# Two-layer encoder with attention, convolution, retention and gated feed-forward blocks

A Trainium2 kernel in raw Bass, and a series of changes to it. Each change is traced through the code, then its result is given.

The kernel runs 512 tokens of width 1024 through two layers: attention beside a 31-tap convolution, then retention, each followed by a layer norm, a gated feed-forward block and another norm. Weights stream through the sync engine in numbered chunks; the scalar engine makes the high part of each chunk and VectorE or Pool the low part, and the tensor engine multiplies the split operands into eight PSUM banks. The engines are ordered only by counting semaphores, among them `lo_made` and `seam_lo_made` for split chunks, `part_made` and `chunk_used` for finished products, `gate_read` and `up_read` for freed banks, and `x_normed` for normalised halves of token tiles. Pool computes the reciprocal square roots and orders many of its own dependent instructions with `mine`, which raises `pool_own` and waits for the count kept in `own[0]`. Several loops run on the chip through `Fori`, so their awaited values are computed from the trip index.

## The inputs

The reference program's inputs, by name, type and shape:

~~~text
x: float32 [1, 512, 1024]
l0_w_in: float32 [1024, 1792]
l0_q_norm_g: float32 [64]
l0_k_norm_g: float32 [64]
l0_dw_w: float32 [31, 512]
l0_dw_b: float32 [512]
l0_conv_norm_g: float32 [512]
l0_conv_norm_b: float32 [512]
l0_w_out: float32 [1024, 1024]
l0_ln_mix_g: float32 [1024]
l0_ln_mix_b: float32 [1024]
l0_ffn_w_gate: float32 [1024, 2816]
l0_ffn_w_up: float32 [1024, 2816]
l0_ffn_w_down: float32 [2816, 1024]
l0_ln_ffn_g: float32 [1024]
l0_ln_ffn_b: float32 [1024]
l1_w_in: float32 [1024, 6144]
l1_log_decay_fwd: float32 [4]
l1_log_decay_bwd: float32 [4]
l1_ret_norm_g: float32 [2048]
l1_w_out: float32 [2048, 1024]
l1_ln_mix_g: float32 [1024]
l1_ln_mix_b: float32 [1024]
l1_ffn_w_gate: float32 [1024, 2816]
l1_ffn_w_up: float32 [1024, 2816]
l1_ffn_w_down: float32 [2816, 1024]
l1_ln_ffn_g: float32 [1024]
l1_ln_ffn_b: float32 [1024]
~~~

## The kernel

This version passes the check below. Parts that the changes do not touch are left out, as marked.

~~~python
from contextlib import ExitStack
import numpy as np
import concourse.bass as bass
from concourse import mybir
ALU = mybir.AluOpType
ACT = mybir.ActivationFunctionType
AX = mybir.AxisListType
F32 = mybir.dt.float32
F32R = mybir.dt.float32r
P = 128
SEQ = 512
D = 1024
TT = SEQ // P
KD = D // P
N = 512
HIDDEN = 2816
NH = HIDDEN // P
CHUNK = 2048
ALPHA = 4.0 ** 0.25
LN_EPS, RMS_EPS = 1e-5, 1e-6
GRID_W, THETA = 64, 10000.0
HEADS, KV, HD = 8, 2, 64
QK = (HEADS + KV) * HD
CT = 4
TAPS = 31
PAD = TAPS // 2
RH, RK, RV = 4, 256, 512
SPAN = 2 * SEQ - P
C_GLU = (0, 5)
C_KV = 2
C_Q = 3
# ... lines 32 to 34 left out
C_RET = C_DOWN0 + NH // 2
# ... lines 36 to 38 left out
N_CHUNKS = C_DOWN1 + NH // 2
SEAMS = (C_OUT0, C_FFN0, C_RET, C_FFN1)
SIDE_A, SIDE_B = (0, 1, 4, 5), (2, 3, 6, 7)
K_BANKS = (6, 7)
SCORE_BANKS, TURN_BANKS, OUT_BANKS, CONV_BANK, SPARE = (0, 1), (5, 2), (3, 6), 4, 7
BACK_BANKS = (4, 0, 1, 7)
BATCH = 4
BATCHES = -(-TAPS // BATCH)
STEPS = HEADS * TT
GROUP = 4
OUT_TO_FEATURES = (14, 22, 30)
CONV_TO_TOKENS = (23, 25, 27, 29)
CONV_TO_FEATURES = STEPS
LAST_STEP = STEPS + 4
FREE = 4
def build_encoder(nc, ins, out):
    ctx = ExitStack()
    with ctx:
# ... lines 57 to 101 left out
        KB = 1024
# ... lines 103 to 145 left out
        ps = ctx.enter_context(nc.psum_tensor("ps", [P, 8, N], F32))
        def f32(ap):
            return ap.bitcast(F32)
        def sem(name):
            return ctx.enter_context(nc.semaphore(name))
# ... lines 151 to 250 left out
        PM_RET = PM_DOWN0 + 3
# ... lines 252 to 255 left out
        def by_row_tile(w):
            return w.rearrange("(k p) n -> p k n", p=P)
# ... lines 258 to 270 left out
        def wait_split(eng, c):
            for n, seam in enumerate(SEAMS):
                if seam <= c < seam + 2:
                    eng.wait_ge(seam_lo_made, 2 * n + c - seam + 1)
                    return
            eng.wait_ge(lo_made, Chunk(c).lo)
        def load(eng, ch, src, looped=False):
            if looped:
                eng.wait_ge(lo_made, ch.lo - 2)
            elif ch.first >= 2:
                wait_split(eng, ch.first - 2)
            k, n = src.shape[1], src.shape[2]
            eng.dma_start(raw[ch.s][:].rearrange("p (k n) -> p k n", k=k), src)\
               .then_inc(raw_landed[ch.s], 16)
        def make_hi(act, ch):
# ... lines 286 to 288 left out
            act.activation(w_hi[ch.s][:], raw[ch.s][:], ACT.Copy).then_inc(hi_made, 1)
        def make_lo(eng, ch, made=lo_made):
            eng.wait_ge(hi_made, ch.c + 1)
            eng.tensor_tensor(w_lo[ch.s][:], raw[ch.s][:], f32(w_hi[ch.s][:]), ALU.subtract)\
               .then_inc(made, 1)
        def y_bank(q):
            return (6, 7, 4, 5)[q % 4] if q < 20 else q % 4
        block = ctx.enter_context(nc.Block())
        @block.sync
        def _(sp):
            def load_glu(p, part):
                col = A0 + 512 * part + 256 * p
                load(sp, Chunk(C_GLU[p] + part), W0[:, :, col:col + 256])
            for t in range(TT):
                sp.dma_start(x_tok[:, t, :], ins["x"][0, t * P:(t + 1) * P, :]).then_inc(x_landed[t], 16)
                if t % 2:
                    load_glu(0, t // 2)
            load(sp, Chunk(C_KV), W0[:, :, 512:768])
            for j in range(2):
                load(sp, Chunk(C_Q + j), W0[:, 4 * j:4 * j + 4, 0:512])
            for part in range(2):
                load_glu(1, part)
            for j in range(4):
                load(sp, Chunk(C_OUT0 + j), WO0[:, 2 * j:2 * j + 2, :])
            def norm_params(d, name):
                sp.dma_start(ln_gb[:, 0, :], ins[f"{name}_g"].partition_broadcast(P)).then_inc(gb_landed, 16)
                sp.dma_start(ln_gb[:, 1, :], ins[f"{name}_b"].partition_broadcast(P)).then_inc(gb_landed, 16)
            def ffn_loads(layer, c_ffn, c_down):
                for i in range(2):
                    for k, w in enumerate((gate_w[layer], up_w[layer])):
                        load(sp, Chunk(c_ffn + 2 * i + k), w[:, :, i * 256:i * 256 + 256])
                with sp.Fori(2, NH // 2) as i:
                    load(sp, Chunk(c_ffn, i), gate_w[layer][:, :, bass.ds(i * 256, 256)], looped=True)
                    load(sp, Chunk(c_ffn + 1, i), up_w[layer][:, :, bass.ds(i * 256, 256)], looped=True)
                for j in range(NH // 2):
                    if j == 2:
                        sp.wait_ge(x_normed, 8 * (2 * layer + 1))
                        norm_params(2 * layer + 1, f"l{layer}_ln_ffn")
                    load(sp, Chunk(c_down + j), down_w[layer][:, 2 * j:2 * j + 2, :])
            sp.wait_ge(conv_turned, TT)
            norm_params(0, "l0_ln_mix")
            ffn_loads(0, C_FFN0, C_DOWN0)
            for c in range(2):
                load(sp, Chunk(C_RET + c), W1[:, :, D * c:D * c + 256])
            sp.wait_ge(x_normed, 8 * 2)
            sp.dma_start(rope1[:], ins["rope1"]).then_inc(rope1_landed, 16)
            for h in range(RH):
                if h:
                    for c in range(2):
                        load(sp, Chunk(C_RET + c + 6 * h), W1[:, :, D * c + RK * h:D * c + RK * h + 256])
                for c in range(4):
                    col = 2 * D + RH * RV * (c // 2) + RV * h
                    load(sp, Chunk(C_RET + 2 + c + 6 * h), W1[:, 4 * (c % 2):4 * (c % 2) + 4, col:col + RV])
            for j in range(8):
                if j == 2:
                    sp.wait_ge(rot_made, 4 * RH)
                    norm_params(2, "l1_ln_mix")
                kt, col = 4 * (j % 4), N * (j // 4)
                load(sp, Chunk(C_OUT1 + j), WO1[:, kt:kt + 4, col:col + N])
            ffn_loads(1, C_FFN1, C_DOWN1)
            for t in range(TT):
                for half in range(2):
                    sp.wait_ge(x_normed, 8 * 3 + 2 * t + half + 1)
                    sp.dma_start(out[0, t * P:(t + 1) * P, N * half:N * half + N], x_tok[:, t, N * half:N * half + N])\
                        .then_inc(out_landed, 16)
            sp.wait_ge(out_landed, 16 * 2 * TT)
        @block.gpsimd
        def _(pool):
            own = [0]
            def mine(instruction):
                own[0] += 1
                instruction.then_inc(pool_own, 1)
                pool.wait_ge(pool_own, own[0])
            mine(nc.gpsimd.memset(ident[:], 0.0))
            mine(nc.gpsimd.affine_select(out=ident[:], in_=ident[:], compare_op=ALU.not_equal, fill=1.0,
                                         base=0, pattern=[[-1, P]], channel_multiplier=1))
            mine(nc.gpsimd.memset(minus_one[:], -1.0))
            nc.gpsimd.memset(minus_half[:], -0.5).then_inc(consts_made, 1)
            nc.gpsimd.memset(zpad[:], 0.0).then_inc(consts_made, 1)
            for z in (kT_hi, kT_lo):
                nc.gpsimd.memset(f32(z[:]), 0.0).then_inc(consts_made, 1)
            pool.wait_ge(par_landed, 16 * 6)
            for x in range(2):
                for out_half, (a, b) in enumerate(((0, 1), (1, 0))):
                    for in_half, table in enumerate((a, b)):
                        dims = slice(HD // 2 * in_half, HD // 2 * (in_half + 1))
                        nc.gpsimd.tensor_tensor(rope_gain[:, :, x, out_half, dims], rope0[:, :, table, :],
                                                qk_gain[:, x, dims].unsqueeze(1).broadcast_to([P, TT, HD // 2]), ALU.mult)\
                            .then_inc(rope_gain_made, 1)
            added = [0]
            def add_taps(count):
                for n in range(added[0], min(added[0] + count, TAPS - 1)):
                    pool.wait_ge(part_tapped, n + 2)
                    if n:
                        pool.wait_ge(part_added, n)
                    nc.gpsimd.tensor_tensor(acc[:, 1, :], acc[:, 1, :], tap_part[:, n % 4, :], ALU.add)\
                        .then_inc(part_added, 1)
                    added[0] += 1
            add_taps(6)
            for t in range(TT):
                pool.wait_ge(k_ms_made, t + 1)
                mine(nc.gpsimd.tensor_tensor(k_rstd[:, t, :], k_ms[:, t, :], minus_half[:, 0:KV], ALU.pow))
                pool.wait_ge(k_turn_made, 2 * t + 2)
                for copy in range(2):
                    nc.gpsimd.tensor_tensor(k_roped[:, t, :, copy, :], k_turned[:, t, :].rearrange("p (h d) -> p h d", d=HD),
                                            k_rstd[:, t, :].unsqueeze(2).broadcast_to([P, KV, HD]), ALU.mult)\
                        .then_inc(k_roped_made, 1)
            add_taps(20)
            for t in range(TT):
                pool.wait_ge(q_ms_made, t + 1)
                nc.gpsimd.tensor_tensor(q_scale[:, t, :], q_ms[:, t, :], minus_half[:, 0:HEADS], ALU.pow)\
                    .then_inc(q_scale_made, 1)
            add_taps(TAPS)
            def diagonals(b):
                first, count = BATCH * b, min(BATCH, TAPS - BATCH * b)
                if b >= 2:
                    pool.wait_ge(diag_lo_made, b - 1)
                nc.gpsimd.tensor_tensor(diag[:, b % 2, 0:count, :], ident[:].unsqueeze(1).broadcast_to([P, count, P]),
                                        conv_par[:, 3, first:first + count].unsqueeze(2).broadcast_to([P, count, P]),
# ... lines 408 to 410 left out
            def attention_step(s):
                b = s // 2
                if s % 2 == 0 and b < BATCHES:
                    count = min(BATCH, TAPS - BATCH * b)
                    pool.wait_ge(diag_hi_made, b + 1)
                    nc.gpsimd.tensor_tensor(diag_lo[:, b % 2, 0:count, :], diag[:, b % 2, 0:count, :],
                                            f32(diag_hi[:, b % 2, 0:count, :]), ALU.subtract).then_inc(diag_lo_made, 1)
                    if b + 2 < BATCHES:
                        diagonals(b + 2)
                if s >= 8 and s % GROUP == 0:
                    divide_outputs(s // GROUP - 2)
                if s in CONV_TO_TOKENS:
                    conv_rsqrt(CONV_TO_TOKENS.index(s))
                if s in (16, 20):
                    make_lo(pool, Chunk(C_OUT0 + (s - 16) // 4), seam_lo_made)
            def conv_rsqrt(t):
                pool.wait_ge(conv_var, t + 1)
                nc.gpsimd.tensor_tensor(rstd[:, t:t + 1], var_eps[:, t:t + 1], minus_half[:, 0:1], ALU.pow)\
                    .then_inc(conv_rstd, 1)
            def divide_outputs(n):
                t, steps = n // 2, slice(GROUP * n, GROUP * (n + 1))
                pool.wait_ge(o_copied, n + 1)
                if t >= 2 and n % 2 == 0:
                    pool.wait_ge(o_turned, t - 1)
                o = o_tok[:, t % 2, GROUP * HD * (n % 2):GROUP * HD * (n % 2 + 1)].rearrange("p (h d) -> p h d", d=HD)
                mine(nc.gpsimd.tensor_tensor(row_inv[:, steps], row_sum[:, steps], minus_one[:], ALU.pow))
                mine(nc.gpsimd.tensor_tensor(o, o_raw[n % 2][:, :, 0, :], o_raw[n % 2][:, :, 1, :], ALU.add))
                nc.gpsimd.tensor_tensor(o, o, row_inv[:, steps].unsqueeze(2).broadcast_to([P, GROUP, HD]), ALU.mult)\
                    .then_inc(o_divided, 1)
            for s in range(STEPS):
                attention_step(s)
            for n in (STEPS // GROUP - 2, STEPS // GROUP - 1):
                divide_outputs(n)
            def norm_rstd(d, t):
                pool.wait_ge(var_made, 4 * d + t + 1)
                mine(nc.gpsimd.tensor_scalar(var_eps[:, t:t + 1], var_eps[:, t:t + 1], LN_EPS, None, ALU.add))
                nc.gpsimd.tensor_tensor(rstd[:, t:t + 1], var_eps[:, t:t + 1], minus_half[:, 0:1], ALU.pow)\
                    .then_inc(rstd_made, 1)
            def seam(d, c):
                norm_rstd(d, 0)
                norm_rstd(d, 1)
                make_lo(pool, Chunk(c), seam_lo_made)
                norm_rstd(d, 2)
                make_lo(pool, Chunk(c + 1), seam_lo_made)
                norm_rstd(d, 3)
            seam(0, C_FFN0)
            seam(1, C_RET)
            pool.wait_ge(x_normed, 8 * 2)
            mine(nc.gpsimd.iota(mask[:], pattern=[[1, SPAN]], base=-(SEQ - P), channel_multiplier=-1,
                                allow_small_or_imprecise_dtypes=True))
            mine(nc.gpsimd.tensor_scalar(ahead[:], mask[:], 0.0, None, ALU.max))
            mine(nc.gpsimd.tensor_tensor(behind[:], ahead[:], mask[:], ALU.subtract))
            base = own[0]
            with pool.Fori(0, RH) as h:
                pool.wait_ge(ret_masked, 4 * h + FREE)
                nc.gpsimd.tensor_tensor(mask[:], ahead[:], decay[:, 0, bass.ds(h, 1)].broadcast_to([P, SPAN]), ALU.mult)\
                    .then_inc(pool_own, 1)
                nc.gpsimd.tensor_tensor(mask_b[:], behind[:], decay[:, 1, bass.ds(h, 1)].broadcast_to([P, SPAN]), ALU.mult)\
                    .then_inc(pool_own, 1)
                pool.wait_ge(pool_own, base + 2 * h + 2)
                nc.gpsimd.tensor_tensor(mask[:], mask[:], mask_b[:], ALU.add).then_inc(exponent_made, 1)
                for t in range(TT):
                    pool.wait_ge(o_var, 4 * h + t + 1)
                    nc.gpsimd.tensor_tensor(rstd[:, t:t + 1], var_eps[:, t:t + 1], minus_half[:, 0:1], ALU.pow)\
                        .then_inc(o_rstd, 1)
            own[0] = base + 2 * RH
            seam(2, C_FFN1)
            for t in range(TT):
                norm_rstd(3, t)
        @block.scalar
        def _(act):
            for dst, src in ((conv_par[:], ins["conv_par"]),
                             (qk_gain[:, 0, :], ins["l0_q_norm_g"].partition_broadcast(P)),
                             (qk_gain[:, 1, :], ins["l0_k_norm_g"].partition_broadcast(P)),
                             (rope0[:], ins["rope0"]),
                             (decay[:], ins["decay"].partition_broadcast(P)),
                             (ret_gain[:], ins["ret_gain"])):
                act.dma_start(dst, src).then_inc(par_landed, 16)
            def xT_tile_hi(stage, t):
                for half in range(2):
                    n = 8 * stage + 2 * t + half
                    act.wait_ge(turned, n + 1)
                    nc.scalar.activation(xT_hi[:, 4 * half:4 * half + 4, t * P:(t + 1) * P],
                                         ps[:, t + 4 * half, :].rearrange("p (k c) -> p k c", c=P), ACT.Copy)\
                        .then_inc(xT_hi_made, 1)
            act.preload_act_table(ACT.Sigmoid)
            for t in range(TT):
# ... lines 498 to 563 left out
            def z_tile_hi():
                act.wait_ge(z_made, 4)
                nc.scalar.activation(z_hi[:], zpad[:, 3, :], ACT.Copy).then_inc(z_hi_made, 1)
            def attention_step(s):
                if s < STEPS:
                    t, h = s // HEADS, s % HEADS
                    act.wait_ge(max_made, s + 1)
                    if s >= 3:
                        act.wait_ge(prob_turned, s - 2)
                    nc.scalar.activation(tmp[s % 3][:], ps[:, SCORE_BANKS[s % 2], :], ACT.Exp, bias=neg_max[:, s:s + 1],
                                         scale=q_scale[:, t, h:h + 1], accum_out=row_sum[:, s:s + 1]).then_inc(exp_made, 1)
                if s == 0:
                    z_tile_hi()
                u = s - 2
                if 0 <= u < STEPS:
                    act.wait_ge(prob_turned, u + 1)
                    if u >= 3:
                        act.wait_ge(head_done, u - 2)
                    nc.scalar.activation(probT_hi[:, u % 3, :], ps[:, TURN_BANKS[u % 2], :], ACT.Copy)\
                        .then_inc(probT_hi_made, 1)
                b = s // 2
                if s % 2 == 0 and b < BATCHES:
                    count = min(BATCH, TAPS - BATCH * b)
                    act.wait_ge(diag_made, b + 1)
                    if b >= 2:
                        act.wait_ge(diag_used, b - 1)
                    nc.scalar.activation(diag_hi[:, b % 2, 0:count, :], diag[:, b % 2, 0:count, :], ACT.Copy)\
                        .then_inc(diag_hi_made, 1)
                if s == 2 * BATCHES + 3:
                    act.wait_ge(diag_used, BATCHES)
                    nc.scalar.activation(acc[:, 3, :], ps[:, CONV_BANK, :], ACT.Identity, bias=conv_par[:, 3, TAPS:TAPS + 1])\
                        .then_inc(conv_copied, 1)
                if s in (15, 19):
                    make_hi(act, Chunk(C_OUT0 + (s - 15) // 4))
                if s >= 8 and s % GROUP == 0:
                    copy_outputs(s // GROUP - 2)
                if s in OUT_TO_FEATURES:
                    output_hi(OUT_TO_FEATURES.index(s))
                if s == CONV_TO_FEATURES:
                    act.preload_act_table(ACT.Silu)
                if s >= CONV_TO_FEATURES:
                    ct = s - CONV_TO_FEATURES
                    act.wait_ge(conv_back, ct + 1)
                    nc.scalar.activation(swished[:, ct, :], ps[:, BACK_BANKS[ct], :], ACT.Silu,
                                         bias=conv_par[:, ct, TAPS + 2:TAPS + 3],
                                         scale=conv_par[:, ct, TAPS + 1:TAPS + 2]).then_inc(silu_made, 1)
                    act.wait_ge(silu_made, ct + 1)
                    nc.scalar.activation(catT_hi[:, 4 + ct, :], swished[:, ct, :], ACT.Copy).then_inc(swish_hi_made, 1)
# ... lines 612 to 625 left out
            def variance(d, t):
                act.wait_ge(mean_made, 4 * d + t + 1)
                nc.scalar.activation(squares[:], x_tok[:, t, :], ACT.Square, bias=minus_mean[:, t:t + 1], scale=D ** -0.5,
                                     accum_out=var_eps[:, t:t + 1]).then_inc(var_made, 1)
                act.wait_ge(var_made, 4 * d + t + 1)
            def seam(d, c):
                variance(d, 0)
                variance(d, 1)
                make_hi(act, Chunk(c))
                xT_tile_hi(d + 1, 0)
                variance(d, 2)
                xT_tile_hi(d + 1, 1)
                make_hi(act, Chunk(c + 1))
                variance(d, 3)
                xT_tile_hi(d + 1, 2)
                xT_tile_hi(d + 1, 3)
            def swiglu(layer, c_ffn, c_down, pm):
                g0, f0 = NH * layer, (NH + 2) * layer
                with act.Fori(0, NH // 2) as i:
                    for m in range(2):
                        if m == 0:
                            act.wait_ge(part_made, pm + 2 * i + 1)
                        else:
                            make_hi(act, Chunk(c_ffn + 2, i))
                            act.wait_ge(chunk_used, c_ffn + 2 * i + 1)
                        act.wait_ge(up_read, f0 + 2 * i + m + 1)
                        nc.scalar.activation(tmp[m][:], ps[:, m, :], ACT.Silu).then_inc(gate_read, 1)
                    for m in range(2):
                        act.wait_ge(up_read, f0 + 2 * i + m + 3)
                        nc.scalar.activation(hT_hi[:, bass.ds(2 * i + m, 1), :], tmp[2 + m][:].unsqueeze(1), ACT.Copy)\
                            .then_inc(h_hi_made, 1)
                    make_hi(act, Chunk(c_ffn + 3, i))
                for j in range(NH // 2 - 2):
                    make_hi(act, Chunk(c_down + j + 2))
            for j in range(2):
                make_hi(act, Chunk(C_OUT0 + 2 + j))
            act.sem_inc(gate_read, 2)
# ... lines 663 to 666 left out
            with act.Fori(0, RH) as h:
# ... lines 668 to 677 left out
                for t in range(TT):
                    if t < TT - 1:
                        act.wait_ge(part_made, PM_RET + 8 * h + 2 + t + 1)
                    else:
                        act.wait_ge(chunk_used, C_RET + 6 * h + 4)
                    nc.scalar.activation(rv_hi[:, t, :], ps[:, SIDE_B[t], :], ACT.Copy).then_inc(rv_hi_made, 1)
                make_hi(act, Chunk(C_RET + 5, h, 6))
                for kt in range(TT):
                    act.wait_ge(ret_masked, 4 * h + kt + 1 + FREE)
                    if kt >= 2:
                        act.wait_ge(sT_used, 3 * h + kt - 1)
                    nc.scalar.activation(sT_hi[:, kt % 2, :], tmp[kt % 2][:], ACT.Copy).then_inc(sT_hi_made, 1)
                make_hi(act, Chunk(C_RET + 6, h, 6))
                for t in range(TT):
                    if t < TT - 1:
                        act.wait_ge(part_made, PM_RET + 8 * h + 5 + t + 1)
                    else:
                        act.wait_ge(chunk_used, C_RET + 6 * h + 6)
                    if t >= 2:
                        act.wait_ge(y_made, 4 * h + t - 1)
                    else:
                        act.wait_ge(rot_lo, 4 * h + 4)
                    nc.scalar.activation(tmp[2 + t % 2][:], ps[:, SIDE_A[t], :], ACT.Silu).then_inc(g_read, 1)
                make_hi(act, Chunk(C_RET + 7, h, 6))
            for q in range(32):
                kt = q % 16
                act.wait_ge(y_turned, q + 1)
                if q >= 8:
                    if q % 4 == 3:
# ... lines 707 to 719 left out
        def _(dve):
            class Own:
                n, per_turn, turn = 0, 0, 0
                def value(self):
                    return self.n + self.per_turn * self.turn if self.per_turn else self.n
            own = Own()
            def mine(instruction, wait=True):
                instruction.then_inc(dve_own, 1)
                own.n += 1
                if wait:
                    dve.wait_ge(dve_own, own.value())
            def xT_tile_lo(stage, t):
                for half in range(2):
# ... lines 733 to 739 left out
            def conv(count):
                for ct, k in taps[tapped[0]:tapped[0] + count]:
                    if k == 0:
                        dve.wait_ge(par_landed, 16 * 6)
                        dve.wait_ge(z_made, ct + 1)
                        nc.vector.tensor_scalar(acc[:, ct, :], zpad[:, ct, k:k + SEQ], conv_par[:, ct, k:k + 1],
                                                conv_par[:, ct, TAPS:TAPS + 1], ALU.mult, ALU.add).then_inc(tap_done, 1)
                    else:
                        dve.wait_ge(tap_done, tapped[0])
                        nc.vector.scalar_tensor_tensor(acc[:, ct, :], zpad[:, ct, k:k + SEQ], conv_par[:, ct, k:k + 1],
                                                       acc[:, ct, :], ALU.mult, ALU.add).then_inc(tap_done, 1)
                    tapped[0] += 1
            for t in range(TT):
# ... lines 753 to 805 left out
            for t in range(TT):
                dve.wait_ge(q_sq_made, t + 1)
                rope_tile(t, 0, SIDE_A[t], HEADS, q_roped[:, t, :], q_roped_made)
                mine(nc.vector.tensor_reduce(q_ms[:, t, :], q_sq[:, t, :].rearrange("p (h d) -> p h d", d=HD), AX.X, ALU.add))
                nc.vector.tensor_scalar(q_ms[:, t, :], q_ms[:, t, :], HD * RMS_EPS, None, ALU.add).then_inc(q_ms_made, 1)
                if t == 0:
                    make_lo(dve, Chunk(C_GLU[1] + 1))
# ... lines 813 to 816 left out
            def attention_step(s):
                if s < STEPS:
                    t, h = s // HEADS, s % HEADS
                    if h == 0:
                        dve.wait_ge(q_scale_made, t + 1)
                    dve.wait_ge(scores_made, s + 1)
                    mine(nc.vector.tensor_reduce(row_max[:, s:s + 1], ps[:, SCORE_BANKS[s % 2], :], AX.X, ALU.max))
                    nc.vector.tensor_scalar(neg_max[:, s:s + 1], row_max[:, s:s + 1], q_scale[:, t, h:h + 1], -1.0,
                                            ALU.mult, ALU.mult).then_inc(max_made, 1)
                if s == 1:
                    dve.wait_ge(z_hi_made, 1)
                    nc.vector.tensor_tensor(z_lo[:], zpad[:, 3, :], f32(z_hi[:]), ALU.subtract).then_inc(z_lo_made, 1)
                u = s - 3
                if 0 <= u < STEPS:
                    dve.wait_ge(probT_hi_made, u + 1)
                    nc.vector.tensor_tensor(probT_lo[:, u % 3, :], ps[:, TURN_BANKS[u % 2], :], f32(probT_hi[:, u % 3, :]),
                                            ALU.subtract).then_inc(probT_lo_made, 1)
                conv(1 if s % 3 == 2 else 2)
                if s in CONV_TO_TOKENS:
                    t = CONV_TO_TOKENS.index(s)
                    dve.wait_ge(conv_turned, t + 1)
                    variance(t, [ps[:, CONV_BANK, :]], conv_var, LN_EPS)
                if s - 1 in CONV_TO_TOKENS:
                    t = CONV_TO_TOKENS.index(s - 1)
                    dve.wait_ge(conv_rstd, t + 1)
                    nc.vector.tensor_scalar(conv_norm[:, t, :], ps[:, CONV_BANK, :], moments[:, t, 0:1], rstd[:, t:t + 1],
                                            ALU.subtract, ALU.mult).then_inc(conv_normed, 1)
                if s in OUT_TO_FEATURES:
                    output_lo(OUT_TO_FEATURES.index(s))
                if s >= CONV_TO_FEATURES:
                    ct = s - CONV_TO_FEATURES
                    dve.wait_ge(swish_hi_made, ct + 1)
                    nc.vector.tensor_tensor(catT_lo[:, 4 + ct, :], swished[:, ct, :], f32(catT_hi[:, 4 + ct, :]), ALU.subtract)\
                        .then_inc(swish_lo_made, 1)
            def variance(t, halves, made, eps):
                for i, x in enumerate(halves):
                    mine(nc.vector.bn_stats(stats[:, t, i, :], x), wait=(i == len(halves) - 1))
                if own.per_turn:
                    dve.sem_inc(stats_seen, 1)
                mine(nc.vector.bn_aggr(moments[:, t, :], stats[:, t, 0:len(halves), :]))
                nc.vector.tensor_scalar(var_eps[:, t:t + 1], moments[:, t, 1:2], eps, None, ALU.add).then_inc(made, 1)
            def output_lo(t):
                dve.wait_ge(att_hi_made, t + 1)
# ... lines 860 to 864 left out
            for j in range(2):
                make_lo(dve, Chunk(C_OUT0 + 2 + j))
            def add_residual(t, half, made=None):
                cols = slice(N * half, N * half + N)
                added = nc.vector.scalar_tensor_tensor(x_tok[:, t, cols], x_tok[:, t, cols], ALPHA, ps[:, t + 4 * half, :],
# ... lines 870 to 872 left out
                else:
                    mine(added, wait=(half == 1))
            def layer_norm(d, tile_sums, halves=(0, 1), turn=True):
                for t in range(TT):
# ... lines 877 to 879 left out
                    sums = x_sum[:, t, 0:1], x_sum[:, t, 1:2]
                    nc.vector.tensor_scalar(minus_mean[:, t:t + 1], *sums, -D ** -1.5, ALU.add, ALU.mult).then_inc(mean_made, 1)
                    mine(nc.vector.tensor_scalar(x_mean[:, t:t + 1], *sums, 1 / D, ALU.add, ALU.mult))
                    if t == 0:
# ... lines 884 to 888 left out
                    if turn and t >= 2:
                        xT_tile_lo(d + 1, t - 2)
                    dve.wait_ge(rstd_made, 4 * d + t + 1)
                    for half in range(2):
                        cols = slice(N * half, N * half + N)
                        nc.vector.scalar_tensor_tensor(x_tok[:, t, cols], ps[:, t + 4 * half, :], rstd[:, t:t + 1],
                                                       ln_gb[:, 1, cols], ALU.mult, ALU.add).then_inc(x_normed, 1)
                if turn:
                    for t in range(TT - 2, TT):
                        xT_tile_lo(d + 1, t)
            def sums(pm, c_last):
                def wait(t):
                    dve.wait_ge(part_made, pm + t + 1) if t < TT - 1 else dve.wait_ge(chunk_used, c_last + 1)
                return wait
            def swiglu(layer, c_ffn, c_down, pm):
                h0, f0 = NH * layer, (NH + 2) * layer
                with dve.Fori(0, NH // 2) as i:
                    make_lo(dve, Chunk(c_ffn + 2, i))
                    for m in range(2):
                        if m == 0:
                            dve.wait_ge(part_made, pm + 2 * i + 2)
                        else:
                            dve.wait_ge(chunk_used, c_ffn + 2 * i + 2)
                        dve.wait_ge(gate_read, f0 + 2 * i + m + 3)
                        nc.vector.tensor_tensor(tmp[2 + m][:], tmp[m][:], ps[:, SIDE_A[2 + m], :], ALU.mult)\
                            .then_inc(up_read, 1)
                        dve.wait_ge(h_hi_made, h0 + 2 * i + m + 1)
                        nc.vector.tensor_tensor(hT_lo[:, bass.ds(2 * i + m, 1), :], tmp[2 + m][:].unsqueeze(1),
                                                f32(hT_hi[:, bass.ds(2 * i + m, 1), :]), ALU.subtract)\
                            .then_inc(h_lo_made, 1)
                    make_lo(dve, Chunk(c_ffn + 3, i))
                for j in range(NH // 2 - 2):
                    make_lo(dve, Chunk(c_down + j + 2))
# ... lines 922 to 930 left out
            with dve.Fori(0, RH) as h:
# ... lines 932 to 978 left out
                for t in range(TT):
                    dve.wait_ge(g_read, 4 * h + t + 1 + FREE)
                    dve.wait_ge(o_normed, 4 * h + t + 1 + FREE)
                    y = y_tok[:, t, bass.ds(h * RV, RV)]
                    nc.vector.tensor_tensor(y, y, tmp[2 + t % 2][:], ALU.mult).then_inc(y_made, 1)
                make_lo(dve, Chunk(C_RET + 7, h, 6))
            assert own.n == start + 16, own.n - start
            own.n = start + 16 * RH
            own.per_turn = 0
            for q in range(32):
                kt, bank = q % 16, y_bank(q)
                dve.wait_ge(yT_hi_made, q + 1)
                nc.vector.scalar_tensor_tensor(yT_lo[:, q % 8, :], ps[:, bank, :], ret_gain[:, kt:kt + 1],
                                               f32(yT_hi[:, q % 8, :]), ALU.mult, ALU.subtract).then_inc(yT_lo_made, 1)
                if q % 4 == 3 and 7 <= q < 28:
                    make_lo(dve, Chunk(C_OUT1 + (q - 7) // 4 + 2))
                if q == 19:
                    for t in range(TT):
                        sums(PM_OUT1A, C_OUT1 + 3)(t)
                        add_residual(t, 0, resid_read)
            dve.wait_ge(resid_read, TT)
            dve.sem_inc(up_read, 2)
            layer_norm(2, sums(PM_OUT1B, C_FFN1 - 1), halves=(1,))
# ... lines 1002 to 1004 left out
        def _(pe):
# ... lines 1006 to 1009 left out
            def weights(ch, k):
                return tuple(w[ch.s][:].rearrange("p (k n) -> p k n", k=k) for w in (w_hi, w_lo))
            def turn(stage, t, ready=lambda half: None):
                for half in range(2):
                    ready(half)
# ... lines 1015 to 1018 left out
            def feature_tiles(ch, banks, bank_free, tokens=slice(0, SEQ), final=True):
                hi, lo = weights(ch, KD)
                for m in range(2):
# ... lines 1022 to 1026 left out
                    if final:
                        last.then_inc(chunk_used if m else part_made, 1)
            def first_tiles(stage, chunks, split, bank_free, turns=lambda t: None):
                for half in range(2):
                    pe.wait_ge(xT_lo_made, 8 * stage + 4 * half + 4)
                    for j, ch in enumerate(chunks):
                        if half == 0:
                            split(j)
                        feature_tiles(ch, SIDE_A[2 * j:2 * j + 2],
                                      (lambda m, j=j: bank_free(j, m)) if half == 0 else (lambda m: None),
                                      slice(half * SEQ // 2, (half + 1) * SEQ // 2), half == 1)
                        if half == 0:
                            turns(2 + j)
            def token_tiles(chunks, banks, rows, cols, bank_free, after_first=lambda: None):
                for j, ch in enumerate(chunks):
                    pe.wait_ge(lo_made, ch.lo)
                    hi, lo = weights(ch, rows)
                    for k in range(rows):
                        for t in range(TT):
                            if j == 0 and k == 0:
                                bank_free(t)
                            row, tok = rows * j + k, slice(t * P, (t + 1) * P)
                            end = j == len(chunks) - 1 and k == rows - 1
                            last = product(ps[:, banks[t], 0:cols], (xT_hi[:, row, tok], xT_lo[:, row, tok]),
                                           (hi[:, k, :], lo[:, k, :]), row == 0, end)
                            if end and t < TT - 1:
                                last.then_inc(part_made, 1)
                    last.then_inc(chunk_used, 1)
                    if j == 0:
                        after_first()
            TAIL = ((0, 0), (0, 1), (1, 0), (0, 2), (1, 1), (0, 3), (1, 2), (1, 3))
# ... lines 1058 to 1099 left out
            def turn_when_normed(stage, t):
                turn(stage, t, lambda half: pe.wait_ge(x_normed, 8 * (stage - 1) + 2 * t + half + 1))
            pe.wait_ge(pool_own, 2)
            for t in range(TT):
                pe.wait_ge(x_landed[t], 16)
                turn(0, t)
            first_tiles(0, [Chunk(0), Chunk(1)], lambda j: wait_split(pe, j), lambda j, m: None)
            token_tiles([Chunk(C_KV)], SIDE_B, KD, 256, lambda t: None)
            def k_transposes():
                pe.wait_ge(k_roped_made, 2 * TT)
                pe.wait_ge(v_lo_made, TT)
                for g in range(KV):
# ... lines 1112 to 1114 left out
                    last.then_inc(k_in_psum, 1)
            token_tiles([Chunk(C_Q), Chunk(C_Q + 1)], SIDE_A, 4, N, lambda t: pe.wait_ge(z_made, 2) if t == 0 else None,
                        k_transposes)
            def q_transposes(t):
# ... lines 1119 to 1127 left out
            feature_tiles(Chunk(C_GLU[1] + 1), SIDE_B[2:4],
                          lambda m: [q_transposes(t) for t in range(2, TT)] if m else pe.wait_ge(kT_lo_made, 4))
            def attention_step(s):
                if s < STEPS:
# ... lines 1132 to 1214 left out
                    pe.wait_ge(att_lo_made, TT)
            out_projection(C_OUT0, 4, (catT_hi, catT_lo),
                           lambda row: pe.wait_ge(swish_lo_made, row - 3) if row >= 4 else None, 1,
                           ((0, 1), (2,), (3,)), before_tiles)
            def swiglu(layer, c_ffn, c_down, stage):
                h0, f0 = NH * layer, (NH + 2) * layer
                first_tiles(2 * layer + 1, [Chunk(c_ffn), Chunk(c_ffn + 1)], lambda j: wait_split(pe, c_ffn + j),
                            lambda j, m: pe.wait_ge((gate_read, up_read)[j], f0 + m + 1),
                            lambda t: turn_when_normed(2 * layer + 1, t))
                with pe.Fori(1, NH // 2) as i:
                    for j, read in enumerate((gate_read, up_read)):
                        ch = Chunk(c_ffn + j, i)
                        pe.wait_ge(lo_made, ch.lo)
                        feature_tiles(ch, SIDE_A[2 * j:2 * j + 2], lambda m: pe.wait_ge(read, f0 + 2 * i + m + 1))
                out_projection(c_down, NH // 2, (hT_hi, hT_lo), lambda row: pe.wait_ge(h_lo_made, h0 + row + 1), stage,
                               ((2, 3), (0, 1)),
                               lambda tiles: pe.wait_ge(up_read, f0 + NH + 2) if tiles == (0, 1) else None)
            swiglu(0, C_FFN0, C_DOWN0, 2)
            def queries_and_keys(h, split, turns=lambda t: None):
                first_tiles(2, [Chunk(C_RET + j, h, 6) for j in range(2)], split,
                            lambda j, m: pe.wait_ge(g_read, 4 * h + 2 * j + m + 1), turns)
            def rest_of_head(h):
                token_tiles([Chunk(C_RET + 2, h, 6), Chunk(C_RET + 3, h, 6)], SIDE_B, 4, N,
                            lambda t: pe.wait_ge(o_normed, 4 * h + t + 1))
                pe.wait_ge(rot_lo, 4 * h + 4)
                for kt in range(TT):
                    for half in range(2):
                        last = product(ps[:, SIDE_A[kt], :], (rk_hi[:, half, kt * P:(kt + 1) * P], rk_lo[:, half, kt * P:(kt + 1) * P]),
                                       (rq_hi[:, half, :], rq_lo[:, half, :]), half == 0, half == 1)
                    last.then_inc(ret_scored, 1)
                pe.wait_ge(rv_lo_made, 4 * h + 4)
                for kt in range(TT):
                    pe.wait_ge(sT_lo_made, 4 * h + kt + 1)
                    for t in range(TT):
                        tok = slice(t * P, (t + 1) * P)
                        last = product(ps[:, SIDE_B[t], :], (sT_hi[:, kt % 2, tok], sT_lo[:, kt % 2, tok]),
                                       (rv_hi[:, kt, :], rv_lo[:, kt, :]), kt == 0, kt == TT - 1)
                        if kt == TT - 1:
                            last.then_inc(o_made, 1)
                    if kt < TT - 1:
                        last.then_inc(sT_used, 1)
                token_tiles([Chunk(C_RET + 4, h, 6), Chunk(C_RET + 5, h, 6)], SIDE_A, 4, N, lambda t: None)
            queries_and_keys(0, lambda j: wait_split(pe, C_RET + j), lambda t: turn_when_normed(2, t))
            with pe.Fori(0, RH - 1) as h:
                rest_of_head(h)
                queries_and_keys(h + 1, lambda j: pe.wait_ge(lo_made, Chunk(C_RET + j, h + 1, 6).lo))
            rest_of_head(RH - 1)
            def turn_y(q):
                if q == 0:
                    pe.wait_ge(o_normed, 4 * RH + FREE)
                elif q == 2:
                    pe.wait_ge(g_read, 4 * RH + FREE)
                if q < RH * TT and q % TT == 0:
                    pe.wait_ge(y_made, 4 * (q // TT + 1))
                if q == 20:
                    pe.wait_ge(resid_read, TT)
                elif q >= 4:
                    pe.wait_ge(yT_lo_made, q - 3)
                for t in range(TT):
                    last = nc.tensor.transpose(ps[:, y_bank(q), t * P:(t + 1) * P],
                                               y_tok[:, t, (q % 16) * P:(q % 16 + 1) * P], ident[:])
                last.then_inc(y_turned, 1)
            def y_part(q, t):
                ch, k, tok = Chunk(C_OUT1 + q // 4), q % 4, slice(t * P, (t + 1) * P)
# ... lines 1279 to 1283 left out
            for q in range(24):
                if q % 4 == 0:
                    wait_split(pe, C_OUT1 + q // 4)
                pe.wait_ge(yT_lo_made, q + 1 if q != 16 else 20)
                for t in range(TT):
                    last = y_part(q, t)
# ... lines 1290 to 1298 left out
            for j, t in TAIL:
                if t == 0:
                    wait_split(pe, C_FFN1 - 2 + j)
                    pe.wait_ge(yT_lo_made, 28 + 4 * j)
                for q in range(24 + 4 * j, 28 + 4 * j):
                    last = y_part(q, t)
# ... lines 1305 to 1321 left out
_PLAIN = ["x", "l0_w_in", "l0_q_norm_g", "l0_k_norm_g", "l0_w_out", "l0_ln_mix_g", "l0_ln_mix_b",
# ... lines 1323 to 1325 left out
def kernel(**inputs):
# ... lines 1327 to 1340 left out
    for name, a in arrays.items():
        feed[f"in_{name}"] = _np.ascontiguousarray(a)
        ins[name] = nc.dram_tensor(f"in_{name}", a.shape, _mybir.dt.from_np(a.dtype), kind="ExternalInput").ap()
    out = nc.dram_tensor("out_0", (1, SEQ, D), _mybir.dt.float32, kind="ExternalOutput").ap()
# ... lines 1345 to 1348 left out
~~~

## The check

Each version is built for the chip and then run in the instruction-level simulator with its race detector on. The run must end, and the outputs must be finite and agree with the reference within bounds. A version can fail by a data race (a PSUM bank conflict among them), a semaphore race, a deadlock, NaN or inf, wrong values, a read of memory that it has not written, or a refusal by the build. The simulator fills memory that was never written with NaN and refuses most reads of bytes that still belong to an earlier tile.

## Change 1, to the kernel above

~~~diff
--- before.py
+++ after.py
@@ -473,7 +473,6 @@
                     pool.wait_ge(o_var, 4 * h + t + 1)
                     nc.gpsimd.tensor_tensor(rstd[:, t:t + 1], var_eps[:, t:t + 1], minus_half[:, 0:1], ALU.pow)\
                         .then_inc(o_rstd, 1)
-            own[0] = base + 2 * RH
             seam(2, C_FFN1)
             for t in range(TT):
                 norm_rstd(3, t)
@@ -641,6 +640,7 @@
                 xT_tile_hi(d + 1, 3)
             def swiglu(layer, c_ffn, c_down, pm):
                 g0, f0 = NH * layer, (NH + 2) * layer
+                act.sem_inc(gate_read, 2)
                 with act.Fori(0, NH // 2) as i:
                     for m in range(2):
                         if m == 0:
~~~

The change removes the assignment to `own[0]` after the Pool engine's retention loop and adds `act.sem_inc(gate_read, 2)` at the start of the scalar engine's `swiglu`. Two things are to be checked: whether each value of `gate_read` awaited in `swiglu` is reached only after the Silu it stands for, and whether each `pool_own` value awaited by `mine` after the loop is reached only after its own instruction.

`act.sem_inc(gate_read, 2)` already stands behind the loop over `make_hi(act, Chunk(C_OUT0 + 2 + j))`, ahead of layer 0's `swiglu`. The added line lifts `gate_read` to 4 before any Silu of `swiglu` has run. With `f0` at 0, the tensor engine in trip 1 awaits `f0 + 2 * i + m + 1`, which is 3 for bank 0 and 4 for bank 1, and both are already met.

Bank 0 stays covered: `pe.wait_ge(lo_made, ch.lo)` depends, through `make_lo`, on `make_hi(act, Chunk(c_ffn + 2, i))`, which the strict-FIFO scalar engine runs behind the first Silu. The second Silu is issued after that `make_hi`, so nothing orders its read of `ps[:, 1, :]` before the matmul that writes bank 1. The PSUM page of the Trainium skill says the hardware does not arbitrate such a collision.

Pool's retention loop raises `pool_own` by 8 outside `mine`. Without the assignment, `mine` awaits `base + 1` at count `base + 8`: a second fault. It lies behind four retention heads, so the bank race is met first.

Verdict: it fails with a data race.

Result: the version failed with a data race.

~~~text
PsumBankConflict: PSUM bank conflict (core 0): PE WRITE(ps) and the earlier Activation READ(ps) both use PSUM bank 1, partitions 0-31, and nothing orders them: the earlier instruction is Activation instruction #191 and engine PE is only synchronized with Activation instructions through #190. Two engines may not access one 2048-byte PSUM bank within the same 32-partition quadrant at the same time, reads included and whether or not their bytes overlap (here partitions 0-127 on Activation and 0-127 on PE): the bank is one single-ported RAM per partition and the hardware does not arbitrate. On trn2 the NEFF runs to completion and NRT reports TRAINIUM_NC_ERROR_TYPE_PSUM_COLLISION (NRT_EXEC_COMPLETED_WITH_ERR, code 1004), a colliding read can return corrupted data and a colliding Activation or DVE write is mostly dropped; measured for every pairing of a PE write, an Activation read or write and a DVE read or write in one block, clean across quadrants and across banks. Order the two with a semaphore wait, or put them on different banks. (neuron-cc's scheduler fences such pairs, in a pass concourse does not run; Tile serializes the accesses to each PSUM bank.)
[cut]
~~~

## Change 2, to the kernel above

~~~diff
--- before.py
+++ after.py
@@ -322,7 +322,7 @@
                     load(sp, Chunk(c_ffn + 1, i), up_w[layer][:, :, bass.ds(i * 256, 256)], looped=True)
                 for j in range(NH // 2):
                     if j == 2:
-                        sp.wait_ge(x_normed, 8 * (2 * layer + 1))
+                        sp.wait_ge(x_normed, 4 * (2 * layer + 1))
                         norm_params(2 * layer + 1, f"l{layer}_ln_ffn")
                     load(sp, Chunk(c_down + j), down_w[layer][:, 2 * j:2 * j + 2, :])
             sp.wait_ge(conv_turned, TT)
~~~

The change lowers the `x_normed` count that the sync engine awaits in `ffn_loads` before `norm_params`, from eight to four times `2 * layer + 1`. Two things are to be checked: whether all of the first `layer_norm`'s reads of `ln_gb` are finished when layer 0's `norm_params` overwrites it, and whether all of the third `layer_norm`'s reads of `ln_gb` are finished when layer 1's `norm_params` does.

Each `layer_norm` raises `x_normed` eight times, from VectorE instructions that read `ln_gb[:, 1, cols]`. In layer 0 the new wait is for 4, two tiles of the first norm. The sync engine reaches it behind its looped loads, and at `i` = 2 the load of `Chunk(c_ffn + 1, i)` awaits `ch.lo - 2`, the split of chunk `c_ffn + 3`. VectorE makes that split in trip 0 after `dve.wait_ge(chunk_used, c_ffn + 2 * i + 2)`, which needs the second half of `first_tiles` for both chunks. Ahead of that half stands `turns(2 + j)` for tile 3, where `turn_when_normed` at stage 1 awaits `x_normed` up to 8. VectorE is strict FIFO, so every read of the first norm has finished.

In layer 1 the new wait is for 12, already passed at `sp.wait_ge(x_normed, 8 * 2)`. The load of chunk `C_FFN1 + 5` still needs the split of `C_FFN1 + 3`, hence `chunk_used` at `C_FFN1 + 2`. The tensor engine gets there only past its stage 3 wait, 8 * 2 + 8 = 24, the third norm's last increment.

Verdict: it passes the check.

Result: the version passed the check.

## Change 3, to the kernel above

~~~diff
--- before.py
+++ after.py
@@ -473,7 +473,6 @@
                     pool.wait_ge(o_var, 4 * h + t + 1)
                     nc.gpsimd.tensor_tensor(rstd[:, t:t + 1], var_eps[:, t:t + 1], minus_half[:, 0:1], ALU.pow)\
                         .then_inc(o_rstd, 1)
-            own[0] = base + 2 * RH
             seam(2, C_FFN1)
             for t in range(TT):
                 norm_rstd(3, t)
~~~

The change removes the assignment that sets `own[0]` to `base + 2 * RH` after the Pool engine's retention loop. Two things are to be checked: whether each `pool_own` value that `mine` awaits after the loop is reached only once the instruction just issued has finished, and whether the `ALU.pow` in `norm_rstd` is ordered after the `LN_EPS` addition to the `var_eps` column it reads.

In `with pool.Fori(0, RH) as h:` two products per trip carry `.then_inc(pool_own, 1)` without passing through `mine`. Over four trips `pool_own` rises by 8, and the last `pool.wait_ge(pool_own, base + 2 * h + 2)` has seen `base + 8`, while `own[0]` still holds `base`. With the assignment gone, `mine` counts on from `base`. `seam(2, C_FFN1)` and the loop over `norm_rstd(3, t)` call it eight times and await `base + 1` to `base + 8`. All eight values are reached before the first of these instructions is issued, so no wait stands for its own instruction.

In `norm_rstd(2, 0)` the `LN_EPS` addition writes `var_eps[:, 0:1]`, and the `ALU.pow` behind it reads that column. The only line between them is the empty wait in `mine`, so the read is unordered against the write. The GPSIMD page of the Trainium skill describes a stale read only of partitions that a different Q7 core wrote, and here each core reads back its own 16, so the rule broken is the simulator's. Its race detector meets an unordered read of `var_eps`.

Verdict: it fails with a data race.

Result: the version failed with a data race.

~~~text
RaceCondition: Single-core race (core 0)
READ(var_eps_77) without proper synchronization with prior op WRITE(var_eps_77) which is Pool instruction #164, but this READ is only synchronized with Pool instructions through #163.
Prior Instruction I-683 :  PL TensorScalarPtr wait:S[var_made]>=9 out=[dt.float32@var_eps_77_set:[[4, 128], [1, 1]]] in=[dt.float32@var_eps_77_set:[[4, 128], [1, 1]], 0.00001] op0=AluOpType.add reverse0=False op1=AluOpType.bypass reverse1=False apply_transpose=False is_tensor_scalar_addr=False is_scalar_tensor_tensor=False is_tensor_tensor_scan=False negate_second_output=False  update:S[pool_own]++1
[cut]
~~~
